# A change to a kernel

A Trainium2 kernel in Tile. Each change is traced through the code before it is run; then its result is given, and at the end why.

## The inputs

From the reference program:

~~~python
D_MODEL = 1024
BATCH = 1
SEQ = 1024
DEPTH = 1
HEAD_DIM = 64
DIL_GROUPS = ((128, 1), (512, 4), (2048, 16))
N_DIL_GROUPS = 3
A_HEADS_PER_GROUP = 4
A_HEADS = N_DIL_GROUPS * A_HEADS_PER_GROUP
A_WIDTH = A_HEADS * HEAD_DIM
A_OUT = A_HEADS_PER_GROUP * HEAD_DIM
SB_HEADS = 8
SB_WIDTH = SB_HEADS * HEAD_DIM
BLOCK = 128
ROPE_THETA = 10000.0
MEM_LEN = 256
X_HEADS = 4
X_HEAD_DIM = 128
X_WIDTH = X_HEADS * X_HEAD_DIM
D_FF = ((8 * D_MODEL // 3 + 127) // 128) * 128
CONV_WIDTH = 3
EPS = 1e-6
IN_COLS = 3 * A_WIDTH + 3 * SB_WIDTH + 2 * D_MODEL
kernel_name = "hybrid_dilated_stickbreak_gated_block"
_drawn_inputs = setup_inputs
def setup_inputs(seed: int = 0) -> dict:
    key = jax.random.key(seed)
    ks = jax.random.split(key, 20)
    f32 = jnp.float32
    def w(k, shape, fan_in):
        return jax.random.normal(k, shape, f32) * (fan_in ** -0.5)
    def gain(k, shape):
        return 1.0 + 0.02 * jax.random.normal(k, shape, f32)
    L = DEPTH
    return {
        "x": jax.random.normal(ks[0], (BATCH, SEQ, D_MODEL), f32),
        "mem": jax.random.normal(ks[1], (BATCH, MEM_LEN, D_MODEL), f32),
        "ln_mix_g": gain(ks[2], (L, D_MODEL)),
        "w_in": w(ks[3], (L, D_MODEL, IN_COLS), D_MODEL),
        "b_gate": 0.02 * jax.random.normal(ks[4], (L, 2 * D_MODEL), f32),
        "w_branch_a": w(ks[5], (L, A_OUT, D_MODEL), A_OUT),
        "w_branch_b": w(ks[6], (L, SB_WIDTH, D_MODEL), SB_WIDTH),
        "w_out": w(ks[7], (L, D_MODEL, D_MODEL), D_MODEL),
        "ln_x_g": gain(ks[8], (L, D_MODEL)),
        "ln_mem_g": gain(ks[9], (L, D_MODEL)),
        "w_xq": w(ks[10], (L, D_MODEL, X_WIDTH), D_MODEL),
        "w_xkv": w(ks[11], (L, D_MODEL, 2 * X_WIDTH), D_MODEL),
        "w_xo": w(ks[12], (L, X_WIDTH, D_MODEL), X_WIDTH),
        "ln_ffn_g": gain(ks[13], (L, D_MODEL)),
        "w_up": w(ks[14], (L, D_MODEL, 2 * D_FF), D_MODEL),
        "conv_w": w(ks[15], (L, CONV_WIDTH, 2 * D_FF), CONV_WIDTH),
        "conv_b": 0.02 * jax.random.normal(ks[16], (L, 2 * D_FF), f32),
        "w_down": w(ks[17], (L, D_FF, D_MODEL), D_FF),
        "ln_f_g": gain(ks[18], (D_MODEL,)),
    }
def setup_inputs(seed=0):
    import zlib
    import numpy as np
    out = dict(_drawn_inputs(seed))
    spreads = {}
    factors = {'ln_mix_g': 5.767,
     'b_gate': 8.0,
     'ln_x_g': 8.0,
     'ln_mem_g': 8.0,
     'ln_ffn_g': 3.783,
     'conv_b': 3.973,
     'ln_f_g': 2.902}
    for name, (base, spread) in spreads.items():
        noise = np.random.default_rng([zlib.crc32(name.encode()), seed]).standard_normal(out[name].shape)
        drawn = base * np.exp(spread * noise) if base else spread * noise
        out[name] = __import__('jax').numpy.asarray(drawn.astype(out[name].dtype))
    for name, factor in factors.items():
        out[name] = (out[name] * factor).astype(out[name].dtype)
    return out
~~~

## The kernel

This version passes the check below. Parts that the changes do not touch are left out, as marked.

~~~python
from contextlib import ExitStack
import concourse.bass as bass
import concourse.tile as tile
from concourse import mybir
from concourse._compat import with_exitstack
F32 = mybir.dt.float32
F32R = mybir.dt.float32r
AF = mybir.ActivationFunctionType
ALU = mybir.AluOpType
PSUM = bass.MemoryType.PSUM
DRAM = bass.MemoryType.DRAM
P = 128
T = 1024
D = 1024
NK = D // P
HT = 512
MEM = 256
EPS = 1e-6
NEG = -1.0e30
DIL = (1, 4, 16)
NA = 6
NS = 4
# ... lines 23 to 47 stand in the diff
        raw = bp.tile([P, n], F32, tag="wr", name="wr", bufs=3)
        nc.sync.dma_start(raw, dram)
        return raw
    def split(raw):
        n = raw.shape[1]
        hi = bp.tile([P, n], F32R, tag="wh", name="wh", bufs=4)
        lo = bp.tile([P, n], F32R, tag="wl", name="wl", bufs=4)
# ... lines 55 to 62 stand in the diff
        hi = bp.tile([P, NK, HT], F32R, tag="a2h", name="a2h", bufs=2)
        lo = bp.tile([P, NK, HT], F32R, tag="a2l", name="a2l", bufs=2)
        return hi, lo
    def mm3(ps, wl, rl, first, last):
        (wh, wo), (rh, ro) = wl, rl
        nc.tensor.matmul(ps, wh, rh, start=first, stop=False)
        nc.tensor.matmul(ps, wh, ro, start=False, stop=False)
        nc.tensor.matmul(ps, wo, rh, start=False, stop=last)
    def hilo(hi, lo, ps, scale=None):
        if scale is None:
            nc.scalar.activation(hi, ps, AF.Copy)
            nc.vector.tensor_tensor(lo, ps, f(hi), op=ALU.subtract)
# ... lines 75 to 87 stand in the diff
            tp = pp.tile([P, 512], F32, tag="tr", name="trg", bufs=2)
            for i, xn in enumerate(xns):
# ... lines 90 to 100 stand in the diff
    cst = ap.tile([P, 512], F32, name="cst")
# ... lines 102 to 149 stand in the diff
            for h in range(2):
                for kk in range(4):
# ... lines 152 to 165 stand in the diff
            if dil == 1:
                nc.scalar.activation(xs[:, h * HT:(h + 1) * HT], ps[h], AF.Copy)
            else:
                nc.scalar.activation(xs.rearrange("p (r l) -> p r l", r=dil)[:, :, h * n:(h + 1) * n],
# ... lines 170 to 177 stand in the diff
        nc.vector.tensor_tensor(qb[0:64], src[64:128], f(qb[64:128]), op=ALU.subtract)
        return qa, qb
# ... lines 180 to 187 stand in the diff
            nc.gpsimd.dma_start(kh[b], kh[a])
# ... lines 189 to 201 stand in the diff
        if g not in tab:
            c = ap.tile([P, T], F32, tag="cos", name="cos")
# ... lines 204 to 209 stand in the diff
        for b in range(4):
            o = (b ^ 1) * 32
            nc.gpsimd.dma_start(xw[b * 32:(b + 1) * 32], xs[o:o + 32])
        nc.vector.tensor_tensor(xs, xs, c, op=ALU.mult)
        nc.gpsimd.tensor_tensor(xw, xw, s, op=ALU.mult)
        nc.vector.tensor_tensor(xs, xs, xw, op=ALU.add)
        return xs
    pairs = {}
    def proj_pair(p):
        st = pairs[p] = {}
        dil = DIL[p // 2] if p < NA else 1
        jq, jk, jv = (p, 6 + p, 12 + p) if p < NA else (18 + p - NA, 22 + p - NA, 26 + p - NA)
        def do_q():
            xs = evac_perm(jq, dil)
            if p < NA:
# ... lines 225 to 236 stand in the diff
        st = pairs[p]
        if g == 2:
            win, c0, n, mask, blocks = (i // 2) * 256, (i % 2) * P, P, bdiag, [i]
        else:
            nb = 8 if g == 0 else 2
            if i % nb == 0:
                win, c0, n, mask, blocks = i * P, 0, P, band[:, 128:256], [i]
            else:
                win, c0, n, mask, blocks = (i - 1) * P, 0, 256, band, [i - 1, i]
        nb = len(blocks)
        ps = pp.tile([P, 512], F32, tag="zz", name="zs", bufs=2)
        sp = ap.tile([P, 2, 256], F32, tag="kg", name="sp", bufs=4)
        ost = ap.tile([P, OW], F32, tag="ost", name="ost", bufs=3)
        nm = ap.tile([P, 2], F32, tag="nm", name="nm", bufs=3)
        for a in range(2):
            q, (kh, kl) = st["q"][a], st["k"][a]
            z = ps[:, a * 256:(a + 1) * 256]
            ql = q[:, i * P:(i + 1) * P]
            nc.tensor.matmul(z, ql, kh[:, win:win + 256], start=True, stop=False)
            nc.tensor.matmul(z, ql, kl[:, win:win + 256], start=False, stop=True)
        for a in range(2):
            nc.vector.tensor_tensor_reduce(sp[:, a, :n], ps[:, a * 256 + c0:a * 256 + c0 + n], mask, 1.0, NEG * 2,
                                           ALU.add, ALU.max, ost[:, 128 + a:129 + a])
        nc.vector.tensor_scalar(nm, ost[:, 128:130], -0.125, None, op0=ALU.mult)
        for a in range(2):
            nc.scalar.activation(sp[:, a, :n], sp[:, a, :n], AF.Exp, scale=0.125, bias=nm[:, a:a + 1],
                                 accum_out=ost[:, 130 + a:131 + a])
        tp = pp.tile([P, 512], F32, tag="tr", name="trp", bufs=2)
        for a in range(2):
            for b in range(nb):
                o = (a * nb + b) * P
                nc.tensor.transpose(tp[:, o:o + P], sp[:, a, b * P:(b + 1) * P], ident)
# ... lines 269 to 280 stand in the diff
        elif g == 1:
            r, b = i // 2, i % 2
            nc.gpsimd.dma_start(o_d.rearrange("(l r) c -> r l c", r=4)[r, b * P:(b + 1) * P, cols], ost)
        else:
            for e in range(2):
                nc.gpsimd.dma_start(o_d.rearrange("(l r) c -> r l c", r=16)[2 * i + e, :, cols],
                                    ost[e * 64:(e + 1) * 64])
    def combine(t4):
        tps = [pp.tile([P, 512], F32, tag="tr", name="trc", bufs=2) for _ in range(2)]
        for q in range(4):
            t = t4 * 4 + q
            c = ap.tile([P, 3, 2, OW], F32, tag="kg", name="cmb", bufs=4)
            nc.gpsimd.dma_start(c.rearrange("p a b c -> p (a b c)"), o_d[t * P:(t + 1) * P, :])
            m = c[:, :, :, 128:130]
            l = c[:, :, :, 130:132]
            w = ap.tile([P, 8, 2, 2], F32, tag="cw", name="cw", bufs=2)
            mx = w[:, 3]
            nc.vector.tensor_tensor(mx, m[:, 0], m[:, 1], op=ALU.max)
            nc.vector.tensor_tensor(mx, mx, m[:, 2], op=ALU.max)
            e = w[:, 0:3]
            for g in range(3):
                nc.vector.tensor_tensor(e[:, g], m[:, g], mx, op=ALU.subtract)
            nc.scalar.activation(e.rearrange("p a b c -> p (a b c)"), e.rearrange("p a b c -> p (a b c)"), AF.Exp,
                                 scale=0.125)
            el = w[:, 4:7]
            for g in range(3):
                nc.vector.tensor_tensor(el[:, g], e[:, g], l[:, g], op=ALU.mult)
            nc.vector.tensor_tensor(el[:, 0], el[:, 0], el[:, 1], op=ALU.add)
            nc.vector.tensor_tensor(el[:, 0], el[:, 0], el[:, 2], op=ALU.add)
            nc.vector.reciprocal(w[:, 7], el[:, 0])
            y = ap.tile([P, 2, 2, 64], F32, tag="ost", name="ycmb", bufs=3)
            ys = ap.tile([P, 2, 2, 64], F32, tag="at", name="yscr", bufs=4)
            for g in range(3):
                nc.vector.tensor_tensor(e[:, g], e[:, g], w[:, 7], op=ALU.mult)
                dst = y if g == 0 else ys
                for b in range(2):
                    nc.vector.tensor_tensor(dst[:, b], c[:, g, b, 0:128].rearrange("p (h d) -> p h d", h=2),
                                            e[:, g, b].unsqueeze(2).to_broadcast([P, 2, 64]), op=ALU.mult)
                if g:
                    nc.vector.tensor_tensor(y, y, ys, op=ALU.add)
            for b in range(2):
                nc.tensor.transpose(tps[b][:, q * P:(q + 1) * P], y[:, b].rearrange("p h d -> p (h d)"), ident)
        for b in range(2):
            ye = ap.tile([P, 512], F32, tag="at", name="ye", bufs=4)
            nc.scalar.activation(ye, tps[b], AF.Copy)
            nc.gpsimd.dma_start(yt_d[b, :, t4 * HT:(t4 + 1) * HT], ye)
    av_cur = {}
    def sb_unit(p, i):
        st = pairs[p]
        L = P * (i + 1)
        if i % 4 == 0:
            av_cur[p] = pp.tile([P, 512], F32, tag="av", name="avs", bufs=1)
        av = av_cur[p]
        pieces = [(0, L)] if L <= 512 else ([(0, 384), (384, 640)] if L == 640 else [(0, 512), (512, L)])
        ats = []
        for a in range(2):
            q, (kh, kl) = st["q"][a], st["k"][a]
            ql = q[:, i * P:(i + 1) * P]
            kp = ap.tile([P, T], F32, tag="kg", name="kp", bufs=4)
            gg = ap.tile([P, T], F32, tag="kg", name="gg", bufs=4)
            for c0, c1 in pieces:
                z = pp.tile([P, 512], F32, tag="zz", name="zz", bufs=2)
                n = max(c1 - c0, 256)
                nc.tensor.matmul(z[:, :n], ql, kh[:, c0:c0 + n], start=True, stop=False)
                nc.tensor.matmul(z[:, :n], ql, kl[:, c0:c0 + n], start=False, stop=True)
# ... lines 346 to 353 stand in the diff
            at = []
            for b0 in range(0, i + 1, 4):
                nb = min(4, i + 1 - b0)
                tp = pp.tile([P, 512], F32, tag="tr", name="tra", bufs=2)
                for b in range(nb):
                    nc.tensor.transpose(tp[:, b * P:(b + 1) * P], gg[:, (b0 + b) * P:(b0 + b + 1) * P], ident)
                s = ap.tile([P, 512], F32, tag="at", name="at", bufs=4)
                nc.scalar.activation(s[:, :nb * P], tp[:, :nb * P], AF.Copy)
                at.append(s)
            ats.append(at)
        for b in range(i + 1):
            for a in range(2):
                nc.tensor.matmul(av[a * 64:(a + 1) * 64, (i % 4) * P:(i % 4 + 1) * P],
                                 st["v"][:, b, a * 64:(a + 1) * 64], ats[a][b // 4][:, (b % 4) * P:(b % 4 + 1) * P],
                                 start=b == 0, stop=b == i)
        if i % 4 == 3:
            ye = ap.tile([P, 512], F32, tag="at", name="ye", bufs=4)
            nc.vector.tensor_copy(ye, av)
            nc.gpsimd.dma_start(yt_d[2 + p - NA, :, (i // 4) * HT:(i // 4 + 1) * HT], ye)
# ... lines 373 to 375 left out
    for p in range(NA + NS):
# ... lines 377 to 381 left out
        for _ in range(ng):
            gemms.append((gate, (gates.pop(0),)))
# ... lines 384 to 388 left out
            while k < ngm and k * nu <= u * ngm:
                gemms[k][0](*gemms[k][1])
                k += 1
            fn(*a)
        while k < len(gemms):
            gemms[k][0](*gemms[k][1])
            k += 1
    def quad(name):
        return [pp.tile([P, HT], F32, tag="mm", name=name, bufs=3) for _ in range(3)] + [
            pp.tile([P, HT], F32, tag="av", name=name, bufs=1)]
    def tok_gemm(th, ch, nkg, wdram, lhs, done):
        ps = quad("mmt")
        for kg in range(nkg):
            ws = list(wchunks(wdram[ch, kg]))
            lh = [lhs(2 * kg + kk) for kk in range(2)]
            for t in range(4):
                ts_ = slice(t * P, (t + 1) * P)
                for kk in range(2):
                    lhi, llo = lh[kk]
# ... lines 408 to 430 stand in the diff
    merged = [act2(), act2()]
    for m in range(NK):
        gs = []
# ... lines 434 to 440 stand in the diff
            ws += [(wh[:, c:c + P], wl[:, c:c + P]) for c in range(0, wh.shape[1], P)]
        for th in range(2):
            hs = slice(th * HT, (th + 1) * HT)
            pa = pp.tile([P, HT], F32, tag="mm", name="pa", bufs=3)
            pbr = pp.tile([P, HT], F32, tag="mm", name="pbr", bufs=3)
            for j in range(6):
                yh, yl = yT[j]
                mm3(pa if j < 2 else pbr, ws[j], (yh[:, hs], yl[:, hs]), j in (0, 2), j in (1, 5))
            ga, gb = gs[0][:, hs], gs[1][:, hs]
            nc.vector.tensor_tensor(ga, pa, ga, op=ALU.mult)
            nc.vector.tensor_tensor(gb, pbr, gb, op=ALU.mult)
            nc.vector.tensor_tensor(ga, ga, gb, op=ALU.add)
            hilo(merged[th][0][:, m], merged[th][1][:, m], ga)
    sa.close()
    hpool = ctx.enter_context(tc.tile_pool(name="hpool", bufs=1))
    h = []
    for t in range(8):
# ... lines 458 to 466 stand in the diff
            tok_gemm(th, ch, 4, w_out, lambda k: (hi[:, k], lo[:, k]), residual)
    def feat_gemm(ps, dram, n2):
        for k0, wh, wl in wchunks(dram):
# ... lines 470 to 512 stand in the diff
            for mt in range(2):
                vs = slice(hd * P, (hd + 1) * P)
                mm3(av, (VM[0][:, mt, vs], VM[1][:, mt, vs]), pl[mt], mt == 0, mt == 1)
            o.append(pair_tile("o"))
            hilo(*o[hd], av)
        for hp in range(2):
            for t in range(4):
                soft(hp, t)
            for e in range(2):
                read(hp, e)
        return o
# ... lines 524 to 556 stand in the diff
                    nc.gpsimd.tensor_copy(u[:, 0:2], carry[:, j])
                nc.scalar.activation(u[:, 2:], ps, AF.Copy)
                cw = V_CW + 3 * j
                nc.scalar.activation(y, ps, AF.Identity, scale=vec[:, cw + 2:cw + 3], bias=vec[:, V_CB + j:V_CB + j + 1])
                if th == 0:
                    nc.gpsimd.tensor_copy(carry[:, j], u[:, HT:HT + 2])
                nc.vector.scalar_tensor_tensor(y, u[:, 1:HT + 1], vec[:, cw + 1:cw + 2], y, op0=ALU.mult, op1=ALU.add)
# ... lines 564 to 591 stand in the diff
    inv = (1.0 / (np.float32(10000.0) ** (np.arange(half, dtype=np.float32) * np.float32(2.0 / 64)))).astype(np.float32)
    ang = np.arange(T, dtype=np.float32)[:, None] * inv[None, :]
    cos, sin = np.cos(ang).astype(np.float32), np.sin(ang).astype(np.float32)
    c = np.concatenate([cos, cos, cos, cos], 1).T
    s = np.concatenate([-sin, sin, -sin, sin], 1).T
    tabs = np.stack([np.stack([a.reshape(P, T // d, d).transpose(0, 2, 1).reshape(P, T) for a in (c, s)]) for d in DIL])
    a = np.arange(P)[:, None]
    k = np.arange(256)[None, :]
    dist = a - k + P
    band = np.where((dist >= 0) & (dist <= P), 0.0, NEG)
    k = np.arange(P)[None, :]
    bd = np.where((a >= k) & (a // 64 == k // 64), 0.0, NEG)
    st = np.where(k < a, 0.0, NEG)
    consts = np.concatenate([np.eye(P), band, bd, st], 1).astype(np.float32)
    return np.ascontiguousarray(tabs.astype(np.float32)), np.ascontiguousarray(consts)
def _lay_out(i):
    import numpy as np
    a = {k: np.asarray(v) for k, v in i.items()}
    c = np.ascontiguousarray
    def feat(w, nk=None):
        k, n = w.shape
        return c(w.reshape(k // P, P, n // P, P).transpose(2, 1, 0, 3).reshape(n // P, P, k))
    def tok(w):
        k, n = w.shape
        return c(w.reshape(k // 256, 2, P, n // HT, HT).transpose(3, 0, 2, 1, 4).reshape(n // HT, k // 256, P, 1024))
    def col(v):
        return v.reshape(-1, P).T
    w_in = feat(a["w_in"][0])
    w_br = c(np.concatenate([feat(a["w_branch_a"][0]), feat(a["w_branch_b"][0])], 2))
    cw = a["conv_w"][0].reshape(3, 2 * NF, P).transpose(2, 1, 0).reshape(P, -1)
    vecs = c(np.concatenate([col(a["ln_mix_g"][0]), col(a["ln_x_g"][0]), col(a["ln_mem_g"][0]), col(a["ln_ffn_g"][0]),
                             col(a["b_gate"][0]), col(a["conv_b"][0]), cw], 1))
# ... lines 624 to 630 stand in the diff
    }
def _program(arrays):
    import concourse.bacc as _bacc
    import concourse.tile as _tile
    from concourse import mybir as _mybir
    nc = _bacc.Bacc("TRN2", target_bir_lowering=False, num_devices=1)
    args = [nc.dram_tensor(f"in_{n}_dram", a.shape, _mybir.dt.from_np(a.dtype), kind="ExternalInput").ap()
            for n, a in arrays.items()]
    args.append(nc.dram_tensor("out_0_dram", (T, D), F32, kind="ExternalOutput").ap())
    with _tile.TileContext(nc, schedule_with_timeline_sim=True) as tc:
        hybrid_layer(tc, *args)
    return nc
def kernel(**inputs):
    from concourse.bass_utils import run_bass_kernel_spmd as _run
    arrays = _lay_out(inputs)
    nc = _program(arrays)
    r = _run(nc, [{f"in_{n}_dram": a for n, a in arrays.items()}], core_ids=[0])
    return r.results[0]["out_0_dram"].reshape(1, T, D)
~~~

## The check

Each version is built for the chip and then run in the instruction-level simulator with its race detector on. The run must end, and the outputs must be finite and agree with the reference within bounds. A version can fail by a data race, a semaphore race, a deadlock, NaN or inf, wrong values, a read of memory that it has not written, or a refusal by the build. The simulator fills memory that was never written with NaN and refuses most reads of bytes that still belong to an earlier tile. Tile gives a tile its slot at its first write; tiles of one tag take their slots in the order in which the code first writes them, while other ready work may be reordered; a deadlock over slots is found when the kernel is built.

## Change 1, to the kernel above

~~~diff
--- before.py
+++ after.py
@@ -23,25 +23,25 @@
 DFF = 2816
 NF = DFF // P
 OW = 132
+NST = 11
 GATES = (0, 0, 0, 0, 0, 0, 1, 1, 1)
 TAIL_MIX = 4
 V_MIX, V_X, V_MEM, V_FFN, V_BG, V_CB, V_CW, V_N = 0, 8, 16, 24, 32, 48, 92, 224
 @with_exitstack
-def hybrid_layer(ctx: ExitStack, tc: tile.TileContext, x, mem, w_in, w_br, w_out, w_xq, w_xk, w_xv, w_xo, w_up,
+def hybrid_layer(ctx: ExitStack, tc: tile.TileContext, x, xT, mem, memT, w_in, w_br, w_out, w_xq, w_xk, w_xv, w_xo, w_up,
                  w_down, vecs, ln_f, consts, tabs, out):
     nc = tc.nc
     cp = ctx.enter_context(tc.tile_pool(name="cp", bufs=1))
     dp = ctx.enter_context(tc.tile_pool(name="dp", bufs=1, space=DRAM))
     bp = ctx.enter_context(tc.tile_pool(name="bp", bufs=1))
     pp = ctx.enter_context(tc.tile_pool(name="pp", bufs=1, space=PSUM))
-    skv = ExitStack()
-    kvp = skv.enter_context(tc.tile_pool(name="kvp", bufs=1, side="right"))
     ident = cp.tile([P, P], F32, name="ident")
     vec = cp.tile([P, V_N], F32, name="vec")
-    neghalf = cp.tile([P, 1], F32, name="neghalf")
+    neghalf = cp.tile([P, 8], F32, name="neghalf")
     ga_d = dp.tile([16, P, T], F32, name="ga_d")
     yt_d = dp.tile([6, P, T], F32, name="yt_d")
     o_d = dp.tile([T, NA * OW], F32, name="o_d")
+    rs_d = dp.tile([T], F32, name="rs_d")
     def f(ap):
         return ap.bitcast(F32)
     def raw_w(dram, n=1024):
@@ -55,8 +55,8 @@
         nc.scalar.activation(hi, raw, AF.Copy)
         nc.vector.tensor_tensor(lo, raw, f(hi), op=ALU.subtract)
         return hi, lo
-    def wchunks(dram, n=1024):
-        raw = raw_w(dram, n)
+    def wchunks(dram, n=1024, raw=None):
+        raw = raw_w(dram, n) if raw is None else raw
         for c in range(0, n, 512):
             yield (c // P, ) + split(raw[:, c:min(n, c + 512)])
     def act2():
@@ -75,13 +75,8 @@
         else:
             nc.scalar.activation(hi, ps, AF.Copy, scale=scale)
             nc.vector.scalar_tensor_tensor(lo, ps, scale, f(hi), op0=ALU.mult, op1=ALU.subtract)
-    def rstd_of(xt, junk):
-        ss = bp.tile([P, 1], F32, tag="ss", name="ss", bufs=4)
-        nc.scalar.activation(junk, xt, AF.Square, accum_out=ss)
-        nc.vector.tensor_scalar(ss, ss, 1.0 / D, EPS, op0=ALU.mult, op1=ALU.add)
-        rs = bp.tile([P, 1], F32, tag="rs", name="rs", bufs=4)
-        nc.gpsimd.tensor_tensor(rs, ss, neghalf, op=ALU.pow)
-        return rs
+    def rstd(ss, n=1):
+        nc.gpsimd.tensor_tensor(ss, ss, neghalf[:, :n], op=ALU.pow)
     def transpose_gain(xns, dst, gain):
         n = len(xns)
         for k in range(NK):
@@ -90,11 +85,11 @@
                 nc.tensor.transpose(tp[:, i * P:(i + 1) * P], xn[:, k * P:(k + 1) * P], ident)
             hi, lo = dst(k)
             hilo(hi, lo, tp[:, :n * P], vec[:, gain + k:gain + k + 1])
-    def normed(xt, junk, dst=None):
-        rs = rstd_of(xt, junk)
-        dst = xt if dst is None else dst
-        nc.vector.tensor_scalar(dst, xt, rs, None, op0=ALU.mult)
-        return dst
+    def row_bcast(cols, n):
+        tp = pp.tile([P, 512], F32, tag="tr", name="trr", bufs=2)
+        for i in range(n):
+            nc.tensor.transpose(tp[:, i * P:(i + 1) * P], cols[:, i:i + 1].to_broadcast([P, P]), ident)
+        return tp
     sa = ExitStack()
     ap = sa.enter_context(tc.tile_pool(name="ap", bufs=1, side="right"))
     nc.vector.memset(neghalf, -0.5)
@@ -102,48 +97,41 @@
     band = cst[:, 0:256]
     bdiag = cst[:, 256:384]
     strict = cst[:, 384:512]
-    KT = (kvp.tile([P, 4, MEM], F32R, name="kth"), kvp.tile([P, 4, MEM], F32R, name="ktl"))
-    VM = (kvp.tile([P, 2, HT], F32R, name="vmh"), kvp.tile([P, 2, HT], F32R, name="vml"))
     nT = [act2(), act2()]
-    def junk():
-        return ap.tile([P, D], F32, tag="kg", name="junk", bufs=4)
-    mts = []
-    for t in range(2):
-        mt = ap.tile([P, D], F32, tag="kg", name="mt", bufs=4)
-        nc.sync.dma_start(mt, mem[t * P:(t + 1) * P, :])
-        mts.append(mt)
+    J0 = (0, 6, 12)
+    nc.sync.dma_start(vec, vecs)
+    raw0 = [raw_w(w_in[J0[0]])]
+    ws0 = []
+    for k in range(NK):
+        xt = ap.tile([P, T], F32, tag="xs", name="xt", bufs=4)
+        nc.sync.dma_start(xt, xT[k])
+        if k < 2:
+            raw0.append(raw_w(w_in[J0[k + 1]]))
+        for h in range(2):
+            hilo(nT[h][0][:, k], nT[h][1][:, k], xt[:, h * HT:(h + 1) * HT], vec[:, V_MIX + k:V_MIX + k + 1])
     nc.sync.dma_start(ident, consts[:, 0:P])
-    nc.sync.dma_start(vec, vecs)
-    xts = []
+    nc.sync.dma_start(cst, consts[:, P:])
+    rs8 = ap.tile([P, 8], F32, name="rs8")
     for t in range(8):
-        xt = ap.tile([P, D], F32, tag="st", name="xt", bufs=9)
-        nc.sync.dma_start(xt, x[t * P:(t + 1) * P, :])
-        xts.append(xt)
-    nc.sync.dma_start(cst, consts[:, P:])
-    mT = [ap.tile([P, 4, MEM], F32R, tag="xs", name="mT", bufs=4) for _ in range(4)]
-    transpose_gain([normed(mt, junk()) for mt in mts], lambda k: (mT[k // 4][:, k % 4], mT[2 + k // 4][:, k % 4]), V_MEM)
-    def mem_k():
-        for j in range(4):
-            ps = pp.tile([P, MEM], F32, tag="mm", name="pk", bufs=3)
-            for k0, wh, wl in wchunks(w_xk[j]):
-                for kk in range(4):
-                    k, ks = k0 + kk, slice(kk * P, (kk + 1) * P)
-                    mm3(ps, (wh[:, ks], wl[:, ks]), (mT[k // 4][:, k % 4], mT[2 + k // 4][:, k % 4]), k == 0, k == NK - 1)
-            hilo(KT[0][:, j], KT[1][:, j], ps)
-    def mem_v():
-        ps = [pp.tile([P, HT], F32, tag="mm", name="pv", bufs=3) for _ in range(2)]
-        for kg in range(4):
-            for k0, wh, wl in wchunks(w_xv[kg]):
-                k = 2 * kg + k0 // 4
-                for t in range(2):
-                    ts_ = slice(t * P, (t + 1) * P)
-                    mm3(ps[t], (mT[k // 4][:, k % 4, ts_], mT[2 + k // 4][:, k % 4, ts_]), (wh, wl), k == 0, k == NK - 1)
-        for t in range(2):
-            hilo(VM[0][:, t], VM[1][:, t], ps[t])
-    for th in range(2):
-        xns = [normed(xt, junk()) for xt in xts[4 * th:4 * th + 4]]
-        transpose_gain(xns, lambda k: (nT[th][0][:, k], nT[th][1][:, k]), V_MIX)
-        (mem_v if th else mem_k)()
+        xk = ap.tile([P, D], F32, tag="kg", name="xk", bufs=4)
+        nc.sync.dma_start(xk, x[t * P:(t + 1) * P, :])
+        nc.scalar.activation(xk, xk, AF.Square, accum_out=rs8[:, t:t + 1])
+    nc.vector.tensor_scalar(rs8, rs8, 1.0 / D, EPS, op0=ALU.mult, op1=ALU.add)
+    rstd(rs8, 8)
+    rbc = ap.tile([P, T], F32, name="rbc")
+    for q in range(2):
+        nc.vector.tensor_copy(rbc[:, q * HT:(q + 1) * HT], row_bcast(rs8[:, 4 * q:4 * q + 4], 4))
+    zsc = ap.tile([P, 2, 8], F32, name="zsc")
+    nc.vector.tensor_scalar(zsc[:, 0], rs8, 0.125, None, op0=ALU.mult)
+    nc.vector.tensor_scalar(zsc[:, 1], rs8, -0.125, None, op0=ALU.mult)
+    nc.gpsimd.dma_start(rs_d.rearrange("(t p) -> p t", p=P), rs8)
+    rs_p1 = ap.tile([P, 8], F32, name="rs_p1")
+    rs_p2 = ap.tile([P, 8], F32, name="rs_p2")
+    for r in range(4):
+        nc.gpsimd.dma_start(rs_p1[:, 2 * r:2 * r + 2], rs_d.rearrange("(c p r) -> r p c", c=2, r=4)[r])
+    for e in range(2):
+        nc.gpsimd.dma_start(rs_p2[e * 64:(e + 1) * 64], rs_d.rearrange("(l b e) -> e l b", b=8, e=2)[e])
+    rs_perm = {1: rs8, 4: rs_p1, 16: rs_p2}
     def project(j):
         ps = [pp.tile([P, HT], F32, tag="mm", name="mm", bufs=3) for _ in range(2)]
         for k0, wh, wl in wchunks(w_in[j]):
@@ -152,14 +140,32 @@
                     k, ks = k0 + kk, slice(kk * P, (kk + 1) * P)
                     mm3(ps[h], (wh[:, ks], wl[:, ks]), (nT[h][0][:, k], nT[h][1][:, k]), k == 0, k == NK - 1)
         return ps
+    def project_first():
+        bank = lambda tag, bufs: pp.tile([P, HT], F32, tag=tag, name="mm0", bufs=bufs)
+        ps = [[bank("mm", 3), bank("mm", 3)], [bank("mm", 3), bank("av", 1)], [bank("zz", 2), bank("zz", 2)]]
+        for c in range(2):
+            ws = [split(raw0[j][:, c * 512:(c + 1) * 512]) for j in range(3)]
+            for kk in range(4):
+                k, ks = 4 * c + kk, slice(kk * P, (kk + 1) * P)
+                for j in range(3):
+                    for h in range(2):
+                        mm3(ps[j][h], (ws[j][0][:, ks], ws[j][1][:, ks]), (nT[h][0][:, k], nT[h][1][:, k]), k == 0,
+                            k == NK - 1)
+        return dict(zip(J0, ps))
+    ready = project_first()
+    def projected(j):
+        return ready.pop(j) if j in ready else project(j)
+    def evac_rstd(j):
+        ps = projected(j)
+        xs = ap.tile([P, T], F32, tag="xs", name="xr", bufs=4)
+        for h in range(2):
+            hs = slice(h * HT, (h + 1) * HT)
+            nc.vector.tensor_tensor(xs[:, hs], ps[h], rbc[:, hs], op=ALU.mult)
+        return xs
     def gate(j):
-        ps = project(30 + j)
-        g = ap.tile([P, T], F32, tag="xs", name="gpre", bufs=4)
-        for h in range(2):
-            nc.scalar.activation(g[:, h * HT:(h + 1) * HT], ps[h], AF.Identity, bias=vec[:, V_BG + j:V_BG + j + 1])
-        nc.gpsimd.dma_start(ga_d[j], g)
+        nc.gpsimd.dma_start(ga_d[j], evac_rstd(30 + j))
     def evac_perm(j, dil):
-        ps = project(j)
+        ps = projected(j)
         xs = ap.tile([P, T], F32, tag="xs", name="xs", bufs=4)
         n = HT // dil
         for h in range(2):
@@ -170,8 +176,8 @@
                                      ps[h].rearrange("p (l r) -> p r l", r=dil), AF.Copy)
         return xs
     def q_stacks(src):
-        qa = ap.tile([P, T], F32R, tag="st", name="qa", bufs=9)
-        qb = ap.tile([P, T], F32R, tag="st", name="qb", bufs=9)
+        qa = ap.tile([P, T], F32R, tag="st", name="qa", bufs=NST)
+        qb = ap.tile([P, T], F32R, tag="st", name="qb", bufs=NST)
         nc.scalar.activation(qa[0:64], src[0:64], AF.Copy)
         nc.scalar.activation(qb[64:128], src[64:128], AF.Copy)
         nc.vector.tensor_tensor(qa[64:128], src[0:64], f(qa[0:64]), op=ALU.subtract)
@@ -180,8 +186,8 @@
     def k_stacks(src):
         res = []
         for lo, hi in ((0, 64), (64, 128)):
-            kh = ap.tile([P, T], F32R, tag="st", name="kh", bufs=9)
-            kl = ap.tile([P, T], F32R, tag="st", name="kl", bufs=9)
+            kh = ap.tile([P, T], F32R, tag="st", name="kh", bufs=NST)
+            kl = ap.tile([P, T], F32R, tag="st", name="kl", bufs=NST)
             a, b = slice(lo, hi), slice(64 - lo, 128 - lo)
             nc.scalar.activation(kh[a], src[a], AF.Copy)
             nc.vector.tensor_tensor(kl[a], src[a], f(kh[a]), op=ALU.subtract)
@@ -189,13 +195,14 @@
             nc.gpsimd.dma_start(kl[b], kl[a])
             res.append((kh, kl))
         return res
-    def v_tokens(xs):
+    def v_tokens(xs, rs):
         v = ap.tile([P, 8, P], F32, tag="v", name="v", bufs=2)
         for q in range(2):
             tp = pp.tile([P, 512], F32, tag="tr", name="trv", bufs=2)
             for i in range(4):
                 nc.tensor.transpose(tp[:, i * P:(i + 1) * P], xs[:, (4 * q + i) * P:(4 * q + i + 1) * P], ident)
-            nc.vector.tensor_copy(v[:, 4 * q:4 * q + 4, :].rearrange("p a b -> p (a b)"), tp)
+            nc.vector.tensor_tensor(v[:, 4 * q:4 * q + 4, :], tp.rearrange("p (a b) -> p a b", a=4),
+                                    rs[:, 4 * q:4 * q + 4].unsqueeze(2).to_broadcast([P, 4, P]), op=ALU.mult)
         return v
     tab = {}
     def rope(xs, g):
@@ -204,6 +211,10 @@
             s = ap.tile([P, T], F32, tag="sin", name="sin")
             nc.sync.dma_start(c, tabs[g, 0])
             nc.sync.dma_start(s, tabs[g, 1])
+            rp = rbc.rearrange("p (l r) -> p r l", r=DIL[g])
+            for tb in (c, s):
+                tv = tb.rearrange("p (r l) -> p r l", r=DIL[g])
+                nc.vector.tensor_tensor(tv, tv, rp, op=ALU.mult)
             tab[g] = (c, s)
         c, s = tab[g]
         xw = ap.tile([P, T], F32, tag="xs", name="xw", bufs=4)
@@ -225,12 +236,14 @@
                 rope(xs, p // 2)
             st["q"] = q_stacks(xs)
         def do_k():
-            xs = evac_perm(jk, dil)
             if p < NA:
+                xs = evac_perm(jk, dil)
                 rope(xs, p // 2)
+            else:
+                xs = evac_rstd(jk)
             st["k"] = k_stacks(xs)
         def do_v():
-            st["v"] = v_tokens(evac_perm(jv, dil))
+            st["v"] = v_tokens(evac_perm(jv, dil), rs_perm[dil])
         return [do_q, do_k, do_v]
     def dil_unit(p, i):
         g = p // 2
@@ -269,12 +282,15 @@
         pt = ap.tile([P, 512], F32, tag="at", name="pt", bufs=4)
         nc.scalar.activation(pt[:, :2 * nb * P], tp[:, :2 * nb * P], AF.Copy)
         av = pp.tile([P, 512], F32, tag="av", name="avd", bufs=1)
-        for a in range(2):
-            for b in range(nb):
+        for b in range(nb):
+            for a in range(2):
                 o = (a * nb + b) * P
-                nc.tensor.matmul(av[:, a * 64:(a + 1) * 64], pt[:, o:o + P], st["v"][:, blocks[b], a * 64:(a + 1) * 64],
+                nc.tensor.matmul(av[a * 64:(a + 1) * 64, 0:P], st["v"][:, blocks[b], a * 64:(a + 1) * 64], pt[:, o:o + P],
                                  start=b == 0, stop=b == nb - 1)
-        nc.vector.tensor_copy(ost[:, 0:128], av[:, 0:128])
+        ot = ap.tile([P, P], F32, tag="ot", name="ot", bufs=2)
+        nc.scalar.activation(ot, av[:, 0:P], AF.Copy)
+        nc.tensor.transpose(av[:, P:2 * P], ot, ident)
+        nc.vector.tensor_copy(ost[:, 0:128], av[:, P:2 * P])
         cols = slice(p * OW, (p + 1) * OW)
         if g == 0:
             nc.gpsimd.dma_start(o_d[i * P:(i + 1) * P, cols], ost)
@@ -346,8 +362,8 @@
                 n = c1 - c0
                 if c1 == L:
                     nc.vector.tensor_tensor(z[:, n - P:n], z[:, n - P:n], strict, op=ALU.add)
-                nc.scalar.activation(kp[:, c0:c1], z[:, :n], AF.Sigmoid, scale=-0.125)
-                nc.scalar.activation(gg[:, c0:c1], z[:, :n], AF.Sigmoid, scale=0.125)
+                nc.scalar.activation(kp[:, c0:c1], z[:, :n], AF.Sigmoid, scale=zsc[:, 1, i:i + 1])
+                nc.scalar.activation(gg[:, c0:c1], z[:, :n], AF.Sigmoid, scale=zsc[:, 0, i:i + 1])
             rev = kp[:, L - 1::-1] if L == T else kp[:, 0:L][:, ::-1]
             nc.vector.tensor_tensor_scan(rev, rev, rev, 1.0, op0=ALU.mult, op1=ALU.bypass)
             nc.vector.tensor_tensor(gg[:, 0:L - 1], gg[:, 0:L - 1], kp[:, 1:L], op=ALU.mult)
@@ -408,23 +424,37 @@
                     mm3(ps[t], (lhi[:, ts_], llo[:, ts_]), ws[kk][1:], kg == 0 and kk == 0, kg == nkg - 1 and kk == 1)
         for t in range(4):
             done(4 * th + t, ch, ps[t])
+    ssq = {}
     def residual(t, ch, ps):
         hs = h[t][:, ch * HT:(ch + 1) * HT]
         nc.vector.tensor_tensor(hs, ps, hs, op=ALU.add)
-    def norm_T(th, gain, pool):
+        if ch == 0:
+            ssq[t] = bp.tile([P, 2], F32, tag="ss", name="ss", bufs=16)
+        ss = ssq[t]
+        nc.scalar.activation(ps, hs, AF.Square, accum_out=ss[:, ch:ch + 1])
+        nc.vector.tensor_scalar(ss[:, ch:ch + 1], ss[:, ch:ch + 1], 1.0 / D, ss[:, 0:1] if ch else EPS, op0=ALU.mult,
+                                op1=ALU.add)
+        if ch:
+            rstd(ss[:, 1:2])
+    def norm_T(th, gain, scaled):
         hi, lo = act2()
         xns = []
         for t in range(4 * th, 4 * th + 4):
-            xn = pool.tile([P, D], F32, tag="xb", name="xn", bufs=8)
-            xns.append(normed(h[t], xn, xn))
+            rs = ssq[t][:, 1:2]
+            if scaled:
+                xn = xp.tile([P, D], F32, tag="xb", name="xn", bufs=NXB)
+                nc.vector.tensor_scalar(xn, h[t], rs, None, op0=ALU.mult)
+                xns.append(xn)
+            else:
+                xns.append(h[t])
+                nc.vector.tensor_scalar(rs, rs, XS, None, op0=ALU.mult)
         transpose_gain(xns, lambda k: (hi[:, k], lo[:, k]), gain)
         return hi, lo
     yT = []
     for j in range(6):
         raw = raw_w(yt_d[j])
-        tag, nb = ("st", 9) if j < 4 else ("xs", 4)
-        hi = ap.tile([P, T], F32R, tag=tag, name="yh", bufs=nb)
-        lo = ap.tile([P, T], F32R, tag=tag, name="yl", bufs=nb)
+        hi = ap.tile([P, T], F32R, tag="st", name="yh", bufs=NST)
+        lo = ap.tile([P, T], F32R, tag="st" if j else "v", name="yl", bufs=NST if j else 2)
         nc.scalar.activation(hi, raw, AF.Copy)
         nc.vector.tensor_tensor(lo, raw, f(hi), op=ALU.subtract)
         yT.append((hi, lo))
@@ -434,7 +464,7 @@
         for j in (m, 8 + m):
             g = ap.tile([P, T], F32, tag="kg", name="g", bufs=4)
             nc.sync.dma_start(g, ga_d[j])
-            nc.scalar.activation(g, g, AF.Sigmoid)
+            nc.scalar.activation(g, g, AF.Sigmoid, bias=vec[:, V_BG + j:V_BG + j + 1])
             gs.append(g)
         ws = []
         for _, wh, wl in wchunks(w_br[m], 768):
@@ -458,9 +488,54 @@
         ht = hpool.tile([P, D], F32, name=f"h{t}")
         nc.gpsimd.dma_start(ht, x[t * P:(t + 1) * P, :])
         h.append(ht)
-    sx = ExitStack()
-    xp = sx.enter_context(tc.tile_pool(name="xp", bufs=1, side="right"))
+    xp = ctx.enter_context(tc.tile_pool(name="xp", bufs=1, side="right"))
     XS = P ** -0.5
+    NXB = 14
+    NEARLY = 2
+    carry = xp.tile([P, 2 * NF, 2], F32, name="carry")
+    gF = xp.tile([P, D], F32, name="gF")
+    nc.gpsimd.dma_start(gF, bass.AP(tensor=ln_f.tensor, offset=ln_f.offset, ap=[[0, P], [1, D]]))
+    def slot(shape, dt, name):
+        return xp.tile(shape, dt, tag="xb", name=name, bufs=NXB)
+    KV = {}
+    def mem_kv():
+        KT = KV["k"] = (slot([P, 4, MEM], F32R, "kth"), slot([P, 4, MEM], F32R, "ktl"))
+        VM = KV["v"] = (slot([P, 2, HT], F32R, "vmh"), slot([P, 2, HT], F32R, "vml"))
+        mh = [slot([P, 4, MEM], F32R, "mh") for _ in range(2)]
+        ml = [slot([P, 4, MEM], F32R, "ml") for _ in range(2)]
+        for c in range(2):
+            mr = slot([P, 4, MEM], F32, "mr")
+            nc.gpsimd.dma_start(mr, memT[c])
+            for kk in range(4):
+                g = V_MEM + 4 * c + kk
+                hilo(mh[c][:, kk], ml[c][:, kk], mr[:, kk], vec[:, g:g + 1])
+        rsm = xp.tile([P, 2], F32, name="rsm")
+        for t in range(2):
+            mt = slot([P, D], F32, "mt")
+            nc.gpsimd.dma_start(mt, mem[t * P:(t + 1) * P, :])
+            nc.scalar.activation(mt, mt, AF.Square, accum_out=rsm[:, t:t + 1])
+        nc.vector.tensor_scalar(rsm, rsm, 1.0 / D, EPS, op0=ALU.mult, op1=ALU.add)
+        rstd(rsm, 2)
+        rbm = slot([P, MEM], F32, "rbm")
+        nc.vector.tensor_copy(rbm, row_bcast(rsm, 2)[:, :MEM])
+        for j in range(4):
+            ps = pp.tile([P, MEM], F32, tag="mm", name="pk", bufs=3)
+            for k0, wh, wl in wchunks(w_xk[j]):
+                for kk in range(4):
+                    k, ks = k0 + kk, slice(kk * P, (kk + 1) * P)
+                    mm3(ps, (wh[:, ks], wl[:, ks]), (mh[k // 4][:, k % 4], ml[k // 4][:, k % 4]), k == 0, k == NK - 1)
+            kf = slot([P, MEM], F32, "kf")
+            nc.vector.tensor_tensor(kf, ps, rbm, op=ALU.mult)
+            hilo(KT[0][:, j], KT[1][:, j], kf)
+        ps = [pp.tile([P, HT], F32, tag="mm", name="pv", bufs=3) for _ in range(2)]
+        for kg in range(4):
+            for k0, wh, wl in wchunks(w_xv[kg]):
+                k = 2 * kg + k0 // 4
+                for t in range(2):
+                    ts_ = slice(t * P, (t + 1) * P)
+                    mm3(ps[t], (mh[k // 4][:, k % 4, ts_], ml[k // 4][:, k % 4, ts_]), (wh, wl), k == 0, k == NK - 1)
+        for t in range(2):
+            hilo(VM[0][:, t], VM[1][:, t], ps[t], rsm[:, t:t + 1])
     def w_out_half(th):
         hi, lo = merged[th]
         for ch in range(2):
@@ -470,43 +545,46 @@
             for kk in range(4):
                 k, ks = k0 + kk, slice(kk * P, (kk + 1) * P)
                 mm3(ps, (wh[:, ks], wl[:, ks]), (n2[0][:, k], n2[1][:, k]), k == 0, k == NK - 1)
-    def pair_tile(name, tag="xb", bufs=8):
-        t = xp.tile([P, 2, HT], F32R, tag=tag, name=name, bufs=bufs)
+    def pair_tile(name):
+        t = slot([P, 2, HT], F32R, name)
         return t[:, 0], t[:, 1]
     def xq_half(n2):
         q = []
         for j in range(4):
             ps = pp.tile([P, HT], F32, tag="mm", name="pq", bufs=3)
             feat_gemm(ps, w_xq[j], n2)
-            q.append(pair_tile("q", "q", 6))
+            q.append(pair_tile("q"))
             hilo(*q[j], ps)
         return q
-    def x_att(q):
+    def x_att(th, q):
         o, pts = [], {}
+        KT, VM = KV["k"], KV["v"]
         def soft(hp, t):
             ts_ = slice(t * P, (t + 1) * P)
             z = pp.tile([P, 2, MEM], F32, tag="zz", name="zx", bufs=2)
             for e in range(2):
                 hd = 2 * hp + e
                 mm3(z[:, e], (q[hd][0][:, ts_], q[hd][1][:, ts_]), (KT[0][:, hd], KT[1][:, hd]), True, True)
+            sc = ssq[4 * th + t][:, 1:2]
             sm = xp.tile([P, 3, 2], F32, tag="sm", name="sm", bufs=4)
             nc.vector.reduce_max(sm[:, 0], z, axis=mybir.AxisListType.X)
-            nc.vector.tensor_scalar(sm[:, 0], sm[:, 0], -XS, None, op0=ALU.mult)
-            pr = xp.tile([P, 2, MEM], F32, tag="pr", name="pr", bufs=4)
+            nc.vector.tensor_scalar(sm[:, 0], sm[:, 0], sc, -1.0, op0=ALU.mult, op1=ALU.mult)
+            if t % 2 == 0:
+                pts[hp, t // 2] = slot([P, 2, 2, MEM], F32, "pr")
+            pr = pts[hp, t // 2][:, t % 2]
             for e in range(2):
-                nc.scalar.activation(pr[:, e], z[:, e], AF.Exp, scale=XS, bias=sm[:, 0, e:e + 1],
+                nc.scalar.activation(pr[:, e], z[:, e], AF.Exp, scale=sc, bias=sm[:, 0, e:e + 1],
                                      accum_out=sm[:, 1, e:e + 1])
             nc.vector.reciprocal(sm[:, 2], sm[:, 1])
             for e in range(2):
                 nc.vector.tensor_scalar(pr[:, e], pr[:, e], sm[:, 2, e:e + 1], None, op0=ALU.mult)
-            pts[hp, t] = pr
         def read(hp, e):
             hd = 2 * hp + e
             pl = []
             for mt in range(2):
                 tp = pp.tile([P, 512], F32, tag="tr", name="trx", bufs=2)
                 for t in range(4):
-                    nc.tensor.transpose(tp[:, t * P:(t + 1) * P], pts[hp, t][:, e, mt * P:(mt + 1) * P], ident)
+                    nc.tensor.transpose(tp[:, t * P:(t + 1) * P], pts[hp, t // 2][:, t % 2, e, mt * P:(mt + 1) * P], ident)
                 pl.append(pair_tile("pt"))
                 hilo(*pl[mt], tp)
             av = pp.tile([P, HT], F32, tag="zz", name="avx", bufs=2)
@@ -524,33 +602,19 @@
     def xo_half(th, o):
         for ch in range(2):
             tok_gemm(th, ch, 2, w_xo, lambda k: o[k], residual)
-    w_out_half(0)
-    n2 = [norm_T(0, V_X, xp)]
-    w_out_half(1)
-    n2.append(norm_T(1, V_X, xp))
-    q0 = xq_half(n2[0])
-    o0 = x_att(q0)
-    q1 = xq_half(n2[1])
-    o1 = x_att(q1)
-    xo_half(0, o0)
-    n3 = [norm_T(0, V_FFN, xp)]
-    xo_half(1, o1)
-    n3.append(norm_T(1, V_FFN, xp))
-    sx.close()
-    skv.close()
-    mp = ctx.enter_context(tc.tile_pool(name="mp", bufs=1, side="right"))
-    carry = mp.tile([P, 2 * NF, 2], F32, name="carry")
-    gF = mp.tile([P, D], F32, name="gF")
-    nc.gpsimd.dma_start(gF, bass.AP(tensor=ln_f.tensor, offset=ln_f.offset, ap=[[0, P], [1, D]]))
-    def up_half(th):
-        acts = []
-        for fi in range(NF):
+    def up_pair(th, fp, acts):
+        if fp < NEARLY:
+            a2 = xp.tile([P, 2, HT], F32, tag="act", name="act", bufs=NEARLY)
+        else:
+            a2 = slot([P, 2, HT], F32, "act")
+        for e in range(2):
+            fi = 2 * fp + e
             ys = []
             for j in (fi, NF + fi):
                 ps = pp.tile([P, HT], F32, tag="mm", name="pu", bufs=3)
                 feat_gemm(ps, w_up[j], n3[th])
-                u = mp.tile([P, HT + 2], F32, tag="u", name="u", bufs=2)
-                y = mp.tile([P, HT], F32, tag="y", name="y", bufs=4)
+                u = xp.tile([P, HT + 2], F32, tag="u", name="u", bufs=2)
+                y = xp.tile([P, HT], F32, tag="y", name="y", bufs=4)
                 if th == 0:
                     nc.gpsimd.memset(u[:, 0:2], 0.0)
                 else:
@@ -564,28 +628,49 @@
                 nc.vector.scalar_tensor_tensor(y, u[:, 0:HT], vec[:, cw:cw + 1], y, op0=ALU.mult, op1=ALU.add)
                 ys.append(y)
             nc.scalar.activation(ys[0], ys[0], AF.Silu)
-            a = mp.tile([P, HT], F32, tag="act", name="act", bufs=NF)
-            nc.vector.tensor_tensor(a, ys[0], ys[1], op=ALU.mult)
-            acts.append(a)
-        return acts
-    def final(t, ch, ps):
-        residual(t, ch, ps)
-        if ch == 0:
-            return
-        junk = mp.tile([P, D], F32, tag="fo", name="fo", bufs=2)
-        rs = rstd_of(h[t], junk)
-        nc.vector.scalar_tensor_tensor(junk, h[t], rs, gF, op0=ALU.mult, op1=ALU.mult)
-        nc.sync.dma_start(out[t * P:(t + 1) * P, :], junk)
+            nc.vector.tensor_tensor(a2[:, e], ys[0], ys[1], op=ALU.mult)
+            acts.append(a2[:, e])
     def down_half(th, acts):
+        fo = bp.tile([P, 4, D], F32, tag="a2h", name="fo", bufs=2)
         def lhs(k):
-            hi = mp.tile([P, HT], F32R, tag="ah", name="ah", bufs=3)
-            lo = mp.tile([P, HT], F32R, tag="al", name="al", bufs=3)
-            hilo(hi, lo, acts[k])
-            return hi, lo
+            hl = pair_tile("ahl")
+            hilo(*hl, acts[k])
+            return hl
+        def final(t, ch, ps):
+            residual(t, ch, ps)
+            hs = slice(ch * HT, (ch + 1) * HT)
+            ft = fo[:, t % 4]
+            nc.vector.tensor_tensor(ft[:, hs], h[t][:, hs], gF[:, hs], op=ALU.mult)
+            if ch:
+                rs = ssq[t][:, 1:2]
+                nc.vector.tensor_scalar(ft[:, 0:HT], ft[:, 0:HT], rs, None, op0=ALU.mult)
+                nc.scalar.activation(ft[:, HT:], ft[:, HT:], AF.Copy, scale=rs)
+                nc.sync.dma_start(out[t * P:(t + 1) * P, :], ft)
         for ch in range(2):
             tok_gemm(th, ch, NF // 2, w_down, lhs, final)
-    for th in range(2):
-        down_half(th, up_half(th))
+    NP_ = NF // 2
+    w_out_half(0)
+    n2 = [norm_T(0, V_X, False)]
+    mem_kv()
+    q0 = xq_half(n2[0])
+    o0 = x_att(0, q0)
+    w_out_half(1)
+    n2.append(norm_T(1, V_X, False))
+    xo_half(0, o0)
+    n3 = [norm_T(0, V_FFN, True)]
+    q1 = xq_half(n2[1])
+    o1 = x_att(1, q1)
+    acts = [[], []]
+    for fp in range(NEARLY):
+        up_pair(0, fp, acts[0])
+    xo_half(1, o1)
+    n3.append(norm_T(1, V_FFN, True))
+    for fp in range(NEARLY, NP_):
+        up_pair(0, fp, acts[0])
+    down_half(0, acts[0])
+    for fp in range(NP_):
+        up_pair(1, fp, acts[1])
+    down_half(1, acts[1])
 def _tables():
     import numpy as np
     half = 32
@@ -624,7 +709,8 @@
     tabs, consts = _tables()
     xkv = a["w_xkv"][0]
     return {
-        "x": c(a["x"][0]), "mem": c(a["mem"][0]), "w_in": w_in, "w_br": w_br, "w_out": tok(a["w_out"][0]),
+        "x": c(a["x"][0]), "xT": c(a["x"][0].T.reshape(NK, P, T)), "mem": c(a["mem"][0]),
+        "memT": c(a["mem"][0].reshape(MEM, 2, 4, P).transpose(1, 3, 2, 0)), "w_in": w_in, "w_br": w_br, "w_out": tok(a["w_out"][0]),
         "w_xq": feat(a["w_xq"][0]), "w_xk": feat(xkv[:, :512]), "w_xv": tok(xkv[:, 512:])[0],
         "w_xo": tok(a["w_xo"][0]), "w_up": feat(a["w_up"][0]), "w_down": tok(a["w_down"][0]),
         "vecs": vecs, "ln_f": c(a["ln_f_g"]), "consts": consts, "tabs": tabs,
~~~

### Trace

1. The hunks in order.
- Header: `NST = 11`, new inputs `xT` and `memT`, `kvp` removed, `neghalf` is [P, 8], new DRAM tile `rs_d`.
- `wchunks` takes a raw tile. `rstd` works in place. `row_bcast` uses tag `tr`.
- Prologue: `nT` comes from `xT` without the row factor. `rs8`, `rbc`, `zsc`, `rs_p1` and `rs_p2` carry it.
- `project_first` holds banks `mm` x3, `av`, `zz` x2. `evac_rstd` and `gate` change.
- q and k stacks have 11 `st` slots. `v_tokens`, the `rope` tables and the sigmoid scales take rstd.
- `dil_unit`: transposed AV, a new tile `ot`, a second use of the `av` bank.
- `residual` and `norm_T` use `ssq`; `yT` tags move; the gate bias is added at the load.
- `xp`: 14 `xb` slots shared by memory K/V, q, probabilities, o, xn and acts.
- FFN by pairs, `fo` on `a2h`, a new phase order, new host layouts.

2. Arguments. The dict order x, xT, mem, memT, w_in, ... equals the signature. `xT` is `x.T.reshape(NK, P, T)`, so `xT[k]` holds features 128k+p. `memT` is (2, P, 4, MEM), feature 512c+128kk+p, and `V_MEM + 4 * c + kk` matches. Both agree.

3. Prologue slots. `wr` has 3 slots and `raw0` takes exactly 3; nothing asks for a fourth before `project_first` splits them. `xt` uses 4 `xs` slots, each freed by its two `hilo` calls. `wh`/`wl` have 4 slots: c=0 takes 3, c=1 takes the fourth and then two freed by c=0 matmuls that precede it in code. Closed.

4. First banks. `mm` 3, `av` 1, `zz` 2 are live and `tr` 2 are free: 8 banks. Could the held ones block? `J0 = (0, 6, 12)` equals jq, jk, jv of pair 0. `do_q` frees two `mm`, `do_k` frees `mm` and `av`, `do_v` frees `zz`. These need only `xs`, `st`, `v`, `tr` and, for the `rope` tables, `cos` and `sin`. The loop that orders gates against them is partly left out, but after `do_q` a gate's two `mm` tiles fit. No cycle in the printed lines.

5. `row_bcast`: out = in.T @ ident with in[k, m] = rs[k], giving out[m, n] = rs[n] on every partition. `ident` is loaded before it. Four blocks make 512 columns, one bank; `rbc` gets both halves.

6. Permutations. Dilation 4: position 128b+p has r = b//2, l = 128(b%2)+p, token 4l+r = 512c+4p+r. `"(c p r) -> r p c"` into columns 2r:2r+2 gives that. Dilation 16: token 16l+2b+e, and `"(l b e) -> e l b"` gives it on partitions 64e+l. Each DMA writes disjoint bytes of a Tile-tracked tile, after the write of `rs_d` that Tile orders. These are 4-byte runs, 1024 at most in one DMA, spread over 16 engines.

7. Is rstd applied once to each operand? Dilated q and k get it through the tables, multiplied once per g inside `if g not in tab`, with `(l r) -> p r l` matching the xs order. Stick-breaking k gets it by `evac_rstd`, and its q by `zsc[:, ., i]`, whose partition is query 128i+p. V gets it by `rs_perm[dil]`, gates by `evac_rstd`, then bias at the sigmoid. Each once; the mask of -1e30 scaled by a positive factor stays hugely negative.

8. `dil_unit` AV. lhsT is V [keys, 64] and rhs is `pt` [keys, 128 queries]; output partitions are 64a..64a+63. Groups a=0 and a=1 are open together in one bank. Does one `start` clear the other? The Trainium skill's PSUM page says the clear covers only the written 32-partition quadrants: 0,1 against 2,3. Independent. The transpose into `av[:, P:2P]` needs `ot`, which ACT has finished reading from the bank; `ost` is copied afterwards. Rows are queries, columns (h d), as `combine` reads them.

9. `st`: 6 tiles per pair, 11 slots. The twelfth waits for units of the previous pair, which need no new `st` tile. At `yT`, 6 `yh` and 5 `yl` fill 11 exactly; `yl` 0 sits in `v` (4096 bytes, the same size).

10. `residual`: ch=0 writes ss0/D + EPS; ch=1 writes ss1/D + ss0, then the power of -0.5. `accum_out` fills the column before its read. ACT writes `ps` in PSUM as fp32 after DVE read it. 24 tiles on 16 slots: the seventeenth is in `down_half(0)`, when the first four, last read in `x_att(0)`, are free.

11. Cross attention. q has no rstd, and `rs` is multiplied by XS once. `sm` is max * sc * -1 and Exp uses scale `sc`. K has `rbm` by token column, V has `rsm` by token partition. `xo_half(0)` replaces `ssq[0..3]` after `x_att(0)`; `x_att(1)` reads `ssq[4..7]` before `xo_half(1)`. Right.

12. `xb`, 14 slots. `mem_kv` peaks below 14: four memory halves, `rbm`, `kf`, K and V. In `x_att`, first soft: KV 4, q 4, pr 2 = 10; read 0 adds pt 2 and o 1 = 13. At read 1, q0 and q1 are dead: 4+2+2+1+2 old pt+2 pt+1 o = 14. FFN: acts 9, leaving 5 for `ahl`, two per kg. No waiter depends on something behind it. Second half: acts free during ch=1.

13. `a2h`: merged 0 is freed by `w_out_half(0)` for n2[0]; n2[1] takes n2[0]'s slot, free after `xq_half(n2[0])`; n3[0] takes merged 1's slot, freed by `w_out_half(1)`; n3[1] takes n2[1]'s. `fo` needs n3[0] gone, which the last `up_pair(0)` gives. Size 16384 both ways. Each `ft` half is written in its ch before the store. `carry` is written by all th=0 pairs before any th=1 read.

14. Space in bytes per partition. cp about 1440; bp 12288+16384+65536+512 = 94720; together 96160. ap: cst 2048, xs 16384, kg 16384, st 45056, v 8192, cos/sin 8192, rbc 4096, ost 3072, at 8192, ot 1024, small ones about 544: 113184. Sum 209344 of about 212,800. Later phase: 96160 + h 32768 + xp (carry 352, gF 4096, xb 57344, act 8192, u 4160, y 8192, small 160 = 82496) = 211424. About 1.4 KiB spare. Both fit.

15. Operand legality: each new DVE op has at most one PSUM input, GpSimd touches only SBUF, PSUM writes are fp32.

16. Weighing: no fault was reached. The riskiest new access is the double use of the `av` bank in `dil_unit`, closed by `ot` lying between the bank's read and the transpose. What remains is the tight space and the builder's view of the 1-D `rs_d` tile with its strided DMAs. The forecast is a pass.

Verdict before the run: it passes the check (chance of passing: 80 in 100).

### Result

The version passed the check.

## Why change 1 passed

A near version deadlocked:

~~~text
DeadlockException: Deadlock detected!
Tile g_6999 (needed by I-7000, InstDMACopy from kernel.py::466) is waiting for a slot of tag 'kg' of pool 'ap' (bufs=4); all of that tag's slots are held by g_6867, g_6870, g_6933, g_6936.
Tile yl_6860 (needed by I-6862, InstTensorTensor from kernel.py::459) is waiting for a slot of tag 'st' of pool 'ap' (bufs=11); all of that tag's slots are held by yh_6829, yh_6835, yh_6841, yh_6847, yh_6853, yh_6859, yl_6830, yl_6836, yl_6842, yl_6848, yl_6854.
[cut]
~~~

From that version to this one:

~~~diff
--- before.py
+++ after.py
@@ -455,5 +455,5 @@
         raw = raw_w(yt_d[j])
         hi = ap.tile([P, T], F32R, tag="st", name="yh", bufs=NST)
-        lo = ap.tile([P, T], F32R, tag="st", name="yl", bufs=NST)
+        lo = ap.tile([P, T], F32R, tag="st" if j else "v", name="yl", bufs=NST if j else 2)
         nc.scalar.activation(hi, raw, AF.Copy)
         nc.vector.tensor_tensor(lo, raw, f(hi), op=ALU.subtract)
~~~

The easiest place to break was the load of `yT`. The loop `for j in range(6)` makes a `yh` and a `yl` each trip, 12 tiles, and all stay live: every `m` of the merge loop reads all six pairs through `yh, yl = yT[j]`. Tag `st` has `NST = 11` slots. The line `tag="st" if j else "v"`, with `bufs=NST if j else 2`, sends the first `yl` to tag `v`, whose slots are [P, 8, P] fp32, 4096 bytes per partition, the same size as a [P, T] tile. That leaves 6 + 5 = 11 tiles for 11 slots.

The near version put all twelve in `st`. Its message lists six `yh` and five `yl` as holders and `yl_6860` waiting, needed by the `InstTensorTensor` of the last trip. No holder can be released, since each is read up to the last `m`, and the merge loop cannot get that far while its first `pbr` sums wait for that last `yl` and keep their `mm` banks and gates. The `g` tiles on `kg` wait as a consequence: the gates already loaded are used only after the matmuls.

The deciding rule is in the message: a tile waits until a slot of its tag is free. The count comes from the code. The deadlock was found at build, so nothing reached a chip.

The trace in hindsight. Step 9 decided it: "6 `yh` and 5 `yl` fill 11 exactly", with the first `yl` in `v`. The near version's message confirms that count. Step 10 is right: of the 24 `ss` tiles, 16 are made by the `w_out` and `xo` halves, the seventeenth is in `down_half(0)`, and the first four are `ssq[0..3]` of `w_out_half(0)`, last read in `x_att(0)`. Step 12 counts `xb` from lines of `x_att` that are all printed, and its peak of 14 fits the 14 slots; the pass agrees that no deadlock arises there. Step 4 rests on the left-out gate loop, also settled. The pass settles the space doubt and the builder's acceptance of `rs_d`.

To carry over. When a change moves long-lived tiles between tags or alters a tag's `bufs`, count every tile of that tag that stays live together, across the whole loop that creates them, against its slots.
